# A change to a kernel

A Trainium2 kernel in Tile. Each change is traced through the code before it is run; then its result is given, and at the end why.

## The inputs

From the reference program:

~~~python
D_MODEL = 1024
BATCH = 1
SEQ = 2048
DEPTH = 1
D_MIX = 2 * D_MODEL
D_ATT = D_MIX // 2
ATT_HEAD_DIM = 64
ATT_HEADS = D_ATT // ATT_HEAD_DIM
ATT_STEPS = 128
DILATIONS = (1, 4, 16)
D_SSM = D_MIX - D_ATT
SSM_HEAD_DIM = 64
SSM_HEADS = D_SSM // SSM_HEAD_DIM
SSM_GROUPS = 2
SSM_STATE = 128
CONV_WIDTH = 4
CHUNK = 128
D_CONV = D_SSM + 2 * SSM_GROUPS * SSM_STATE
D_IN_PROJ = 4 * D_ATT + D_SSM + D_CONV + SSM_HEADS
SPLITS = (D_ATT, 2 * D_ATT, 3 * D_ATT, 4 * D_ATT, 4 * D_ATT + D_SSM, 4 * D_ATT + D_SSM + D_CONV)
NORM_EPS = 1e-5
kernel_name = 'hybrid_dilated_attn_ssd_block'
_drawn_inputs = setup_inputs
def setup_inputs(seed: int = 0) -> dict:
    key = jax.random.key(seed)
    ks = jax.random.split(key, 14)
    beta = (8.0 * DEPTH) ** -0.25
    f32 = jnp.float32
    x = jax.random.normal(ks[0], (BATCH, SEQ, D_MODEL), f32)
    col_scale = np.ones((D_IN_PROJ,), np.float32)
    col_scale[2 * D_ATT:3 * D_ATT] = beta
    col_scale[4 * D_ATT + D_SSM:4 * D_ATT + 2 * D_SSM] = beta
    w_in = jax.random.normal(ks[1], (DEPTH, D_MODEL, D_IN_PROJ), f32) * (D_MODEL ** -0.5) * jnp.asarray(col_scale)
    conv_w = jax.random.normal(ks[2], (DEPTH, CONV_WIDTH, D_CONV), f32) * (CONV_WIDTH ** -0.5)
    conv_b = 0.02 * jax.random.normal(ks[3], (DEPTH, D_CONV), f32)
    dt0 = jnp.exp(jax.random.uniform(ks[4], (DEPTH, SSM_HEADS), f32, math.log(1e-3), math.log(1e-1)))
    dt_bias = dt0 + jnp.log(-jnp.expm1(-dt0))
    a_log = jnp.log(jax.random.uniform(ks[5], (DEPTH, SSM_HEADS), f32, 1.0, 16.0))
    d_skip = 1.0 + 0.1 * jax.random.normal(ks[6], (DEPTH, SSM_HEADS), f32)
    att_norm_g = 1.0 + 0.1 * jax.random.normal(ks[7], (DEPTH, D_ATT), f32)
    ssm_norm_g = 1.0 + 0.1 * jax.random.normal(ks[8], (DEPTH, D_SSM), f32)
    w_out = jax.random.normal(ks[9], (DEPTH, D_MIX, D_MODEL), f32) * (D_MIX ** -0.5) * beta
    ln_g = 1.0 + 0.1 * jax.random.normal(ks[10], (DEPTH, D_MODEL), f32)
    ln_b = 0.02 * jax.random.normal(ks[11], (DEPTH, D_MODEL), f32)
    return {'x': x, 'w_in': w_in, 'conv_w': conv_w, 'conv_b': conv_b, 'dt_bias': dt_bias,
            'a_log': a_log, 'd_skip': d_skip, 'att_norm_g': att_norm_g, 'ssm_norm_g': ssm_norm_g,
            'w_out': w_out, 'ln_g': ln_g, 'ln_b': ln_b}
def setup_inputs(seed=0):
    import zlib
    import numpy as np
    out = dict(_drawn_inputs(seed))
    spreads = {}
    factors = {'conv_b': 3.806, 'ln_b': 2.849, 'd_skip': 2.683}
    for name, (base, spread) in spreads.items():
        noise = np.random.default_rng([zlib.crc32(name.encode()), seed]).standard_normal(out[name].shape)
        drawn = base * np.exp(spread * noise) if base else spread * noise
        out[name] = __import__('jax').numpy.asarray(drawn.astype(out[name].dtype))
    for name, factor in factors.items():
        out[name] = (out[name] * factor).astype(out[name].dtype)
    return out
~~~

## The kernel

This version passes the check below. Parts that the changes do not touch are left out, as marked.

~~~python
from contextlib import ExitStack
import numpy as np
import concourse.bass as bass
import concourse.tile as tile
from concourse import mybir
from concourse._compat import with_exitstack
F32 = mybir.dt.float32
F32R = mybir.dt.float32r
AF = mybir.ActivationFunctionType
OP = mybir.AluOpType
PSUM = bass.MemoryType.PSUM
DRAM = bass.MemoryType.DRAM
S = 2048
D = 1024
NR = 16
NJ = 128
BIG = 1.0e30
EPS = 1e-5
RR = [4 * (r % 4) + r // 4 for r in range(NR)]
OPTS = dict(schedule_with_timeline_sim=True)
ALPHA = float(np.float32(2.0 ** 0.25))
@with_exitstack
def hybrid_layer(ctx, tc, xT, xc, w52, wv, convw, convb, dtb, alog, dskp, gcol, wout,
                 lng, lnb, tabs, cst, out):
    nc = tc.nc
    def dap(t, off, ap):
        return bass.AP(tensor=t.tensor, offset=t.offset + off, ap=ap)
    ORDER = [*range(8, 16), *range(8)]
    consts = ctx.enter_context(tc.tile_pool(name="consts", bufs=1))
    dram = ctx.enter_context(tc.tile_pool(name="scr", bufs=1, space=DRAM))
    def dtile(name, shape):
        return dram.tile(shape, F32, name=name, tag=name)
    d_qh = [dtile(f"d_qh{i}", [128, S]) for i in range(8)]
    d_ql = [dtile(f"d_ql{i}", [128, S]) for i in range(8)]
    d_kh = [dtile(f"d_kh{i}", [128, S]) for i in range(8)]
    d_kl = [dtile(f"d_kl{i}", [128, S]) for i in range(8)]
    d_za = [dtile(f"d_za{i}", [128, S]) for i in range(8)]
    d_v = [dtile(f"d_v{d}", [16, 128, D]) for d in range(3)]
    d_wc = dtile("d_wc", [12, 7, 128, 1024])
    d_dt = dtile("d_dt", [128, 16, 16])
    d_xs = [dtile(f"d_xs{g}", [16, 128, 4, 128]) for g in range(2)]
    d_zs = [dtile(f"d_zs{g}", [16, 128, 2, 4, 64]) for g in range(2)]
    d_T = {(p, n): dtile(f"d_T{p}{n}", [2, 128, 4, 512]) for p in range(2)
           for n in ("B11", "B21", "B22", "T1", "T2", "T3", "T4")}
    d_cu = [dtile(f"d_cu{i}", [128, 2, 512]) for i in range(12)]
    d_bc = [dtile(f"d_bc{g}", [128, 16, 2, 128]) for g in range(2)]
# ... lines 47 to 55 stand in the diff
    ident = consts.tile([128, 128], F32, name="ident")
    one = consts.tile([128, 1], F32, name="one")
    nc.gpsimd.memset(one, 1.0)
    epst = consts.tile([128, 1], F32, name="epst")
    nc.gpsimd.memset(epst, EPS)
    gc = consts.tile([128, 16], F32, name="gc")
    gn = consts.tile([128, 16], F32, name="gn")
    def evac(i, o, a):
        if i % 2:
            nc.vector.tensor_copy(o, a)
        else:
            nc.scalar.copy(o, a)
    LEFT = ("B11", "T1", "B21", "T2", "B22", "T4", "T3")
    f2 = lambda a: a.rearrange("p r j -> p (r j)")
    c2 = ctx.enter_context(ExitStack())
    with ExitStack() as c1:
# ... lines 72 to 84 left out
        def sums_part(pool, k, r, c):
            b11, b12, b21, b22 = r[0][:, 0:512], r[0][:, 512:1024], r[1][:, 0:512], r[1][:, 512:1024]
            nm, o, a, b = (("T1", b11, b12, b11), ("T3", b12, b22, b12), ("T2", b22, b22, b11),
                           ("T4", b21, b22, b21))[c]
            nc.vector.tensor_tensor(o, a, b, op=OP.subtract)
            t = pool.tile([128, 2, 512], F32R, name="to", bufs=6)
# ... lines 91 to 131 stand in the diff
            nc.vector.scalar_tensor_tensor(t[:, 1], raw, g, t[:, 0].bitcast(F32), op0=OP.mult, op1=OP.subtract)
            nc.sync.dma_start(d_wo[e][:, :, hf * 512:hf * 512 + 512], t.bitcast(F32))
        with tc.tile_pool(name="ts", bufs=1, reuse_waits="tile") as ts, \
                tc.tile_pool(name="xp", bufs=1, reuse_waits="tile") as xp, \
                tc.tile_pool(name="vp", bufs=1, side="right", reuse_waits="tile") as vp:
            xh, xl = [[None, None] for k in range(8)], [[None, None] for k in range(8)]
# ... lines 138 to 143 left out
            def load_v(pc, k):
                c0, w = COLS[pc]
                vh, vl = [vp.tile([128, 272], F32R, name=f"v{p}{k}")[:, 0:w] for p in "hl"]
                raw = vp.tile([128, 272], F32, name="vraw", bufs=5)[:, 0:w]
                nc.sync.dma_start(raw, wv[:, k, c0:c0 + w])
                nc.scalar.copy(vh, raw)
                nc.gpsimd.tensor_tensor(vl, raw, vh.bitcast(F32), op=OP.subtract)
                vw[k] = (vh, vl)
            def v_mm(ps, pc, r, k):
                s = slice(r % 8 * NJ, r % 8 * NJ + NJ)
# ... lines 154 to 183 left out
            for pc in range(4):
# ... lines 185 to 196 left out
                if pc == 0:
# ... lines 198 to 202 left out
                    nc.sync.dma_start(gc, gcol)
                    nc.vector.tensor_scalar(gn, gc, -1.0, None, op0=OP.mult)
# ... lines 205 to 211 left out
                if pc > 1:
                    for e in range(4 * pc - 8, 4 * pc - 4):
                        raw = ts.tile([128, 1024], F32, name="st", bufs=4)
                        nc.sync.dma_start(raw, wout[e * 128:(e + 1) * 128])
                        for hf in range(2):
                            split_w(e, hf, raw[:, 512 * hf:512 * hf + 512],
                                    ts.tile([128, 2, 512], F32R, name="to", bufs=6))
            nc.sync.dma_start(d_dt.rearrange("j r h -> j (r h)"), dtj)
        wp = c1.enter_context(tc.tile_pool(name="wp", bufs=7, reuse_waits="tile"))
# ... lines 221 to 246 stand in the diff
                def f():
                    T.append([tp.tile([128, 4, 512], F32R, name=f"T{nm}{x}") for x in "hl"])
                    for a, t in enumerate(T[-1]):
                        nc.gpsimd.dma_start(t.rearrange("p k t -> p (k t)"),
                                            d_T[p, nm][a].rearrange("p k t -> p (k t)"))
# ... lines 252 to 269 stand in the diff
                q[nm] = wr.tile([128, 4, 128], F32, name="wr")
                queue.dma_start(q[nm], d_us[h][ct] if out else w52[ct][:, 4 * h:4 * h + 4, :])
            def first():
                q["S1"] = wr.tile([128, 4, 128], F32, name="wr")
                load("A11", ct0, 0)
            if part:
                return q, [lambda: load("A11", ct0, 0), lambda: load("A12", ct0, 1), lambda: load("A22", ct1, 1)]
            return q, [first, lambda: load("A12", ct0, 1), lambda: load("A22", ct1, 1), lambda: load("A21", ct1, 0)]
        SUMS = (1, 3, 4, 6)
        def column_side(q, save=None):
            W = []
            tt = lambda o, a, b, op=OP.subtract: nc.vector.tensor_tensor(q[o], q[a], q[b], op=op)
            def slot():
                W.append(wp.tile([128, 2, 4, 128], F32R, name="w"))
            def two(i, nm):
                t = W[i]
                nc.scalar.copy(t[:, 0], q[nm])
                nc.gpsimd.tensor_tensor(t[:, 1], q[nm], t[:, 0].bitcast(F32), op=OP.subtract)
                if save is not None and i in SUMS:
                    nc.sync.dma_start(d_wc[save, i], t.bitcast(F32).rearrange("p a k c -> p (a k c)"))
            def sums():
                tt("S1", "A21", "A22", OP.add)
                tt("A21", "A11", "A21")
            steps = [[], [slot, lambda: two(0, "A11")], [sums, slot, slot, lambda: two(2, "A12")],
                     [lambda: two(1, "S1")], [lambda: tt("A11", "S1", "A11")],
                     [lambda: tt("A12", "A12", "A11"), slot, lambda: two(3, "A11")],
                     [slot, lambda: two(4, "A12")], [slot, lambda: two(5, "A22")], [slot, lambda: two(6, "A21")]]
            return W, [lambda fs=fs: [f() for f in fs] for fs in steps]
        def column_reload(u, q):
            W = []
            def step(i):
                t = wp.tile([128, 2, 4, 128], F32R, name="w")
                if i in SUMS:
                    nc.gpsimd.dma_start(t.rearrange("p a k c -> p (a k c)"), d_wc[u, i])
                else:
                    nm = {0: "A11", 2: "A12", 5: "A22"}[i]
                    nc.scalar.copy(t[:, 0], q[nm])
                    nc.gpsimd.tensor_tensor(t[:, 1], q[nm], t[:, 0].bitcast(F32), op=OP.subtract)
                W.append(t)
            return W, [lambda: None] + [lambda i=i: step(i) for i in range(7)]
        later, count = {}, [0]
        def after(n, f):
            later.setdefault(count[0] + n, []).append(f)
# ... lines 313 to 316 left out
        def products(W, T, fin, to=None):
            def mm(ps, i, start=True):
                w, (th, tl) = W[i], T[i]
                for k in range(4):
                    nc.tensor.matmul(ps, w[:, 0, k], th[:, k], start=start and k == 0, stop=False,
                                     skip_group_check=not start)
                    nc.tensor.matmul(ps, w[:, 0, k], tl[:, k], start=False, stop=False,
                                     skip_group_check=not start)
                    nc.tensor.matmul(ps, w[:, 1, k], th[:, k], start=False, stop=(k == 3),
                                     skip_group_check=not start)
# ... lines 327 to 330 left out
            def put(ci, q, a, e, op=OP.add):
                if to:
                    v = lambda x: x.rearrange("p (s j) -> p s j", j=NJ)
                    nc.vector.tensor_tensor(to(ci, q), v(a), v(e), op=op)
                else:
                    nc.vector.tensor_tensor(e, a, e, op=op)
                after(1, lambda: fin(ci, q, e))
# ... lines 338 to 341 left out
            mm(pc, 1)
            p5 = keep(pc)
            flush()
            mm(pb, 2)
            put(0, 0, pb, p1)
            flush()
            mm(pa, 3, False)
            u2 = keep(pa)
            flush()
            mm(pc, 4, False)
            put(0, 1, pc, u2)
            flush()
            mm(pd, 5)
            p4 = keep(pd)
            flush()
            mm(pa, 6, False)
            put(1, 1, pa, p5)
            put(1, 0, pa, p4, OP.subtract)
            flush()
        def fin_z(p, i):
            def f(ci, q, e):
                nc.scalar.activation(e, e, AF.Silu)
                s = 512 * (2 * p + q)
                nc.sync.dma_start(d_za[i + ci][:, s:s + 512], e)
            return f
        def fin_qk(p, i, scale):
            dh, dl = (d_kh, d_kl) if scale == 1.0 else (d_qh, d_ql)
            def f(ci, q, e):
                hi = ev.tile([128, 512], F32R, name="ev")
                nc.scalar.activation(hi, e, AF.Copy, scale=scale)
                nc.vector.scalar_tensor_tensor(e, e, scale, hi.bitcast(F32), op0=OP.mult, op1=OP.subtract)
                s = slice(512 * (2 * p + q), 512 * (2 * p + q) + 512)
                nc.sync.dma_start(dh[i + ci][:, s], hi.bitcast(F32))
                nc.sync.dma_start(dl[i + ci][:, s], e)
            return f
        def fin_zs(p, i):
# ... lines 378 to 384 stand in the diff
                    nc.sync.dma_start(dap(d_zs[i // 4], 256 * p + (i % 4 + ci) * 64,
                                          [[512, 128], [128 * 512, 16], [1, 64]]),
                                      t[ci].rearrange("p n r j -> p n (r j)"))
            return f
        def fin_u(i):
            def f(ci, q, e):
                nc.sync.dma_start(d_cu[i + ci][:, q], e)
            return f
        def conv_tile(i, U):
            u = cp.tile([128, 19, NJ], F32, name="U", bufs=2)
            for tb in range(2):
                nc.gpsimd.dma_start(u[:, 3 + tb:19:4, :], d_cu[i][:, tb].rearrange("p (s j) -> p s j", j=NJ))
            nc.gpsimd.dma_start(u[:, 0, 1:NJ], d_cu[i][:, 1, 3 * NJ:4 * NJ - 1])
            nc.gpsimd.memset(u[:, 0:3, 0:1], 0.0)
            U.append(u)
        def conv_fin(i, U):
            def f(ci, q, e):
                nc.vector.tensor_copy(U[ci][:, 1 + q, 1:NJ], U[ci][:, 17 + q, 0:NJ - 1])
                if (ci, q) in ((1, 0), (0, 1)):
                    for n, g in enumerate(conv_steps(U[ci], i + ci)):
                        after((0, 1, 2, 3, 5)[n] + 4 * ci, g)
            return f
        def conv_steps(U, i):
            acc = []
            def first():
                acc.append(cp.tile([128, NR, NJ], F32, name="acc", bufs=1))
                nc.scalar.activation(acc[0], U[:, 0:16, :], AF.Copy, scale=cw[:, i, 0:1])
            def tap(j):
                return lambda: nc.vector.scalar_tensor_tensor(acc[0], U[:, j:j + 16, :], cw[:, i, j:j + 1], acc[0],
                                                              op0=OP.mult, op1=OP.add)
            def last():
                o = U[:, 0:16, :].rearrange("p s j -> p (s j)").rearrange("p (n r j) -> p n r j", r=NR, j=8)
# ... lines 417 to 485 left out
        def copy_v(d, b):
            o = (b % 4 * 512 + b // 4 * 32, 8 * b)[d - 1]
            nc.gpsimd.dma_start(d_v[d][b], dap(d_v[0], o * D, [[128 * D, (4, 16)[d - 1]], [D, (32, 8)[d - 1]], [1, D]]))
# ... lines 489 to 602 left out
        def fin_o(i):
            def f(ci, q, e):
                n = 2 * i + ci
                nc.scalar.activation(e, e, AF.Copy, scale=msq[:, n:n + 1])
                nc.vector.scalar_tensor_tensor(e, X[n, q], ALPHA, e, op0=OP.mult, op1=OP.add)
                nc.sync.dma_start(d_o[n][:, 512 * q:512 * q + 512], e)
                row_load(rows_.index((n, q)) + 2)
# ... lines 610 to 615 left out
        jobs = [(0, x) for x in one_ + conv[4:]]
        jobs += [(1, x) for x in one_ + [conv[4], rest[0], conv[5]] + rest[1:]]
        jobs += [(2, x) for x in rest]
        jobs += [(3, ("o", i)) for i in range(8)]
        base = {"c": 40, "s": 32, "q": 0, "k": 8, "z": 24}
        cts = [(base[k] + i, base[k] + i + 1) if k != "o" else (2 * i, 2 * i + 1) for _, (k, i) in jobs]
        T, steps = token_side(0)
# ... lines 623 to 629 left out
            f()
        for f in prep[4:]:
            f()
        q, steps_ = column_load(*cts[1])
        for f in steps_:
            f()
# ... lines 636 to 642 stand in the diff
            sd = sds.enter_context(tc.tile_pool(name="sd", bufs=1, side="right", reuse_waits="tile"))
            H = [sd.tile([128, 512], F32, name=f"H{g}") for g in range(2)]
            def load(i):
                SSD[i] = ssd_load(*units[i])
            for i, at in enumerate(spots):
                n0 = at - count[0]
                after(n0 - 3, lambda i=i: load(i))
                for d, f in ((0, ssd1), (1, ssd2), (1, ssd3), (3, ssd4), (4, ssd5), (5, ssd6), (6, ssd7), (8, ssd8)):
                    after(n0 + d, lambda i=i, f=f: f(SSD[i]))
            after(n0 + 9, out_plan)
        def out_plan():
            nonlocal qq, xp_
            sds.close()
            qk.append(c2.enter_context(tc.tile_pool(name="qk0", bufs=1, side="right", reuse_waits="tile")))
            qq = c2.enter_context(tc.tile_pool(name="qq", bufs=1, side="right", reuse_waits="tile"))
# ... lines 658 to 670 stand in the diff
        cps, sds = ExitStack(), ExitStack()
        cp = cps.enter_context(tc.tile_pool(name="cpa", bufs=1, side="right", reuse_waits="tile"))
        E = mybir.EngineType
        with tc.manual_schedule(engines={E.PE, E.DVE, E.Activation, E.Pool}):
            sub = ExitStack()
# ... lines 676 to 686 stand in the diff
                nT = T
                if m + 1 < len(jobs):
                    ph2 = jobs[m + 1][0]
                    if ph2 == 2 and ph2 == ph:
                        nW, prep = column_reload(m + 1 - 32, q)
                    else:
                        u = rest.index(jobs[m + 1][1]) if ph2 == 1 and jobs[m + 1][1] in rest[1:] else None
                        nW, prep = column_side(q, u)
                    for j, f in enumerate(prep):
# ... lines 696 to 703 stand in the diff
                        for j in range(7):
                            after(j, steps[j])
                if m + 2 < len(jobs):
                    o = jobs[m + 2][0] == 3
                    q2, steps_ = column_load(*cts[m + 2], nc.scalar, m + 2 > 32 and not o, o)
                    for n, f in zip((3, 4, 6, 7), steps_):
                        after(n, f)
                if 10 < m + 1 < len(jobs) and jobs[m + 1][1][0] == "c":
                    Un = [None]
                    after(6, lambda i=jobs[m + 1][1][1], U=Un: (U.clear(), conv_tile(i, U)))
                to = None
                if kind == "c" and p == 0:
                    fin = fin_u(i)
                elif kind == "c":
                    U, U2 = U2 or [], None
                    if not U:
                        after(0, lambda i=i, U=U: conv_tile(i, U))
                    after(4, lambda i=i, U=U: conv_tile(i + 1, U))
                    to = lambda ci, q, U=U: U[ci][:, 5 + q:19:4, :]
# ... lines 723 to 726 left out
                    fin = fin_o(i)
                elif kind == "z":
                    fin = fin_z(p, i)
                else:
                    fin = fin_qk(p, i, -0.125 if kind == "q" else 1.0)
# ... lines 732 to 745 stand in the diff
                    sub.close()
                    cps.close()
                    cp = cps.enter_context(tc.tile_pool(name="cpb", bufs=1, side="right", reuse_waits="tile"))
            while any(later.values()):
                flush()
    if True:
        qk.append(c2.enter_context(tc.tile_pool(name="qk1", bufs=1, side="right", reuse_waits="tile")))
        stp = c2.enter_context(tc.tile_pool(name="stp", bufs=2, side="right", reuse_waits="tile"))
        cm_ = c2.enter_context(tc.tile_pool(name="cm", bufs=1, side="right", reuse_waits="tile"))
        psN = c2.enter_context(tc.tile_pool(name="psN", bufs=2, space=PSUM, reuse_waits="tile"))
        io = c2.enter_context(tc.tile_pool(name="io", bufs=1, reuse_waits="tile"))
        psS = c2.enter_context(tc.tile_pool(name="psS", bufs=4, space=PSUM, reuse_waits="tile"))
        psT = c2.enter_context(tc.tile_pool(name="psT", bufs=2, space=PSUM, reuse_waits="tile"))
        f4 = lambda a: a.rearrange("p a b j -> p (a b j)")
        def load_pair(pr):
            A = pairs.setdefault(pr, dict(pr=pr, num=[], tab={}, v={}, q={0: []}, k=[]))
            A["st"] = stp.tile([128, 192], F32, name="st")
            return A
        def load_dil(A, d):
            pr = A["pr"]
            tb = A["tab"][d] = io.tile([128, 2, (128, 256, 256)[d]], F32, name=f"tb{d}", bufs=1)
# ... lines 767 to 795 left out
        def scores(A, d, qd, half):
            P = io.tile([128, 2, 2, 256], F32, name="P", bufs=3)
            tab = A["tab"][d]
# ... lines 799 to 836 left out
        def transposes(d, qd, half, P):
            pts = {}
            for which in (0, 1):
# ... lines 840 to 842 left out
                tp = psT.tile([128, 2, 2, 128], F32, name="T")
# ... lines 844 to 850 left out
        def values(A, d, qd, half, pts):
            if half == 0:
                if qd == 0:
                    A["num"].append(cm_.tile([128, NR, NJ], F32, name="num", bufs=6))
                A["N"] = psN.tile([128, 512], F32, name="N")
            nm, num, v = A["N"], A["num"][d], A["v"][d]
# ... lines 857 to 877 left out
        def statistics(A, part):
            pr, st, dst = A["pr"], A["st"], d_st[A["pr"]]
# ... lines 880 to 896 left out
        def weights(A, part):
            m_, s_ = A["cm"][:, :, 0], A["cm"][:, :, 1]
            if part == 0:
                mm = A["mm"] = cm_.tile([128, 32], F32, name="mm")
# ... lines 901 to 905 left out
            mm = A["mm"]
            nc.vector.tensor_tensor(s_, s_, m_, op=OP.mult)
            nc.vector.tensor_tensor(mm, s_[:, 0], s_[:, 1], op=OP.add)
            nc.vector.tensor_tensor(mm, mm, s_[:, 2], op=OP.add)
            nc.vector.reciprocal(mm, mm)
            nc.vector.tensor_tensor(m_, m_, mm[:, None, :].to_broadcast([128, 3, 32]), op=OP.mult)
            chain(A).dma_start(dap(d_wd[A["pr"]], 0, [[32, 128], [2 * S, 3], [1, 32]]), m_)
        def weight_load(A, d):
            wb = cm_.tile([128, NR, NJ], F32, name="wb", bufs=3)
            for h in range(2):
                chain(A).dma_start(f2(wb[64 * h:64 * h + 64]),
                                   dap(d_wd[A["pr"]], (d * 2 + h) * S, [[0, 64], [1, S]]))
            return wb
        def combine(A, d, wb=None):
# ... lines 920 to 923 left out
            pu = lambda a: a.rearrange("p (n r j) -> p r n j", r=NR, j=8)
            acc = A.get("acc")
            if d < 3:
                wb = wb or weight_load(A, d)
                eng.tensor_tensor(wb, A["num"][d], wb, op=OP.mult)
                if d == 2 and last:
                    for i in range(4):
                        u7.append(io.tile([128, 2, 2, 128], F32, name="PT", bufs=4).rearrange("p a b t -> p (a b) t"))
                        o7 = u7[i].rearrange("p n (r j) -> p r n j", j=8)
                        eng.tensor_tensor(o7, pv(wb)[:, :, 4 * i:4 * i + 4], pv(acc)[:, :, 4 * i:4 * i + 4],
                                          op=OP.add)
                    return
                if d:
                    eng.tensor_tensor(wb, wb, acc, op=OP.add)
                A["acc"] = wb
                return
            zt = cm_.tile([128, NR, NJ], F32, name="wb", bufs=3)
            nc.sync.dma_start(f2(zt), d_za[pr])
            u = f2(cm_.tile([128, NR, NJ], F32, name="wb", bufs=3))
# ... lines 943 to 953 stand in the diff
        W, SP, u7, free, os_ = {}, {}, [], [], []
        def big(name, dt=F32R):
            pool, n = ring[name]
            return f2(pool.tile([128, NR, NJ], dt, name=name.split("_")[0], bufs=n))
        def load_w(e, name):
            t = big(name)
            nc.gpsimd.dma_start(t, d_wo[e].rearrange("p a c -> p (a c)"))
            W[e] = t[:, 0:D], t[:, D:2 * D]
        def row():
            return f4(io.tile([128, 2, 2, 256], F32, name="P", bufs=3))
        def part(t, a):
            return t[:, a * D:a * D + D].rearrange("p (c t) -> p c t", t=128)
# ... lines 966 to 972 stand in the diff
        def split(n, last=True):
            u, t, c = raw[n], SP[n], slice(0, 8 if last else 7)
            if last:
                nc.vector.tensor_copy(u[:, 7, :], u7[n // 4][:, n % 4])
            nc.scalar.copy(part(t, 0)[:, c], u[:, c])
            nc.vector.tensor_tensor(part(t, 1)[:, c], u[:, c], part(t, 0)[:, c].bitcast(F32), op=OP.subtract)
        def squares(n):
# ... lines 980 to 982 left out
            nc.vector.tensor_reduce(sr[n // 4 % 2][:, n % 4], u.rearrange("p c t -> p t c"), axis=mybir.AxisListType.X, op=OP.add)
        def residual_load(n, queue=nc.sync):
            o = O[n] = os_[n // 2][:, n % 2 * D:n % 2 * D + D] if n < 4 else O.pop(n - 4)
            queue.dma_start(o, d_o[n])
        F = 4
        raw, parts = {}, []
        UT = ["num", "num", "qp"]
        banks = [("S", psS), ("S", psS), ("S", psS), ("S", psS), ("T", psT), ("T", psT)]
        def bank():
            name, pool = banks[0]
            banks.append(banks.pop(0))
            return pool.tile([128, 512], F32, name=name)
        def mm(ps, hf, lhs, es, first, last):
            s = slice(hf * 512, hf * 512 + 512)
            for e in es:
                wh, wl = [w[:, s] for w in W[e]]
                uh, ul = lhs(e)
                nc.tensor.matmul(ps, uh, wh, start=(first and e == es[0]), stop=False)
                nc.tensor.matmul(ps, uh, wl, start=False, stop=False)
                nc.tensor.matmul(ps, ul, wh, start=False, stop=(last and e == es[-1]))
        def mean_square(n):
            pn = psN.tile([128, 512], F32, name="N")
            nc.tensor.matmul(pn[:, 0:1], sr[n // 4 % 2][:, n % 4], one, start=True, stop=(n >= F))
            if n < F:
                nc.tensor.matmul(pn[:, 0:1], q7[:, n], one, start=False, stop=True)
            return pn
# ... lines 1009 to 1019 stand in the diff
            for hf in range(2):
                nc.scalar.copy(parts[n][:, hf * 512:hf * 512 + 512], pss[hf])
# ... lines 1022 to 1029 stand in the diff
            pss = []
            for hf in range(2):
                pss.append(bank())
                mm(pss[hf], hf, lambda e: (part(t, 0)[:, e, :], part(t, 1)[:, e, :]), range(8), True, True)
                if hf == 0:
                    pn = mean_square(n)
            free.append(t)
            return pss, pn
        def add(n, pss, pn):
            r = small[:, 8 * n:8 * n + 1]
            nc.scalar.activation(r, pn[:, 0:1], AF.Sqrt, bias=epst, scale=1.0 / D)
            if n < F:
                for hf in range(2):
                    s = slice(hf * 512, hf * 512 + 512)
                    nc.vector.tensor_tensor(parts[n][:, s], pss[hf], parts[n][:, s], op=OP.add)
                pss = [parts[n][:, 0:512], parts[n][:, 512:D]]
            nc.vector.reciprocal(r, r)
            o = O[n]
            for hf in range(2):
                s = slice(hf * 512, hf * 512 + 512)
                nc.vector.scalar_tensor_tensor(o[:, s], pss[hf], r, o[:, s], op0=OP.mult, op1=OP.add)
        def norm(n):
            o = O[n]
            stt = small[:, 128 + 12 * (n % 2):140 + 12 * (n % 2)].rearrange("p (h c) -> p h c", h=2)
            for hf in range(2):
                nc.vector.bn_stats(stt[:, hf], o[:, hf * 512:hf * 512 + 512])
            mv = small[:, 8 * n + 2:8 * n + 4]
            nc.vector.bn_aggr(mv, stt)
# ... lines 1058 to 1061 left out
            if n == 15:
                for s in (slice(0, 512), slice(512, D)):
                    nc.vector.scalar_tensor_tensor(o[:, s], o[:, s], mv[:, 0:1], lg[:, s], op0=OP.subtract,
                                                   op1=OP.mult)
# ... lines 1066 to 1068 left out
            nm = small[:, 8 * n + 5:8 * n + 6]
# ... lines 1070 to 1074 left out
        def gate(d, eng):
            num = f2(pairs[7]["num"][d])
            eng.tensor_tensor(num, num, zt7, op=OP.mult)
# ... lines 1078 to 1082 left out
        with tc.manual_schedule(engines={E.PE, E.DVE, E.Activation, E.Pool}):
            for i in range(len(todo) + TA + 1):
                if i < len(todo):
                    pr, d, qd, half = todo[i]
                    if i == 0:
                        load_pair(0)
                        for k in range(3):
                            load_dil(pairs[0], k)
                        permute(pairs[0], 1)
                    if (d, qd, half) == (0, 0, 0):
                        permute(pairs[pr], 2)
                    if (d, qd, half) == (2, 0, 0) and pr < 7:
                        permute(pairs[pr + 1], 1)
                    pts[i] = scores(pairs[pr], d, qd, half)
# ... lines 1097 to 1099 left out
                if i > TA:
                    pr, d, qd, half = todo[i - TA - 1]
                    values(pairs[pr], d, qd, half, pts.pop(i - TA - 1))
                    if (d, qd, half) == (1, 3, 1):
                        statistics(pairs[pr], 0)
                    if (d, qd, half) == (2, 3, 1):
                        statistics(pairs[pr], 1)
                        gather(pairs[pr])
                    at = d, qd, half
                    if pr and at[:2] == (0, 2 if pr == 7 else 3):
# ... lines 1110 to 1116 stand in the diff
                        if at == (0, 3, 1):
                            pairs[pr + 1] = load_pair(pr + 1)
                        if at == (1, 0, 0):
                            load_qk(pairs[pr + 1])
                        if (qd, half) == (3, 1) and d < 2:
                            load_dil(pairs[pr + 1], d)
                    elif at == (0, 0, 1):
                        for e, name in enumerate(("kh_0", "kl_0")):
                            load_w(e, name)
                    elif at == (1, 0, 0):
                        for e, name in enumerate(("qh", "ql", "v"), 2):
                            load_w(e, name)
                        zt7 = big("num", F32)
                        nc.gpsimd.dma_start(zt7, d_za[7])
                    elif at == (1, 3, 0):
# ... lines 1132 to 1135 left out
                    elif at == (1, 3, 1):
                        load_w(7, "v")
                    elif at == (2, 0, 0):
                        fetch_parts(1)
                        fetch_early(1)
                    elif at == (2, 1, 0):
                        gate(0, nc.gpsimd)
                    if pr and at == (0, 3, 1):
                        load_dil(pairs[pr], 2)
            A = pairs[7]
# ... lines 1146 to 1178 left out
            e7 = big("wb").rearrange("p (a n t) -> p a n t", n=4, t=128)
# ... lines 1180 to 1240 left out
    A = {}
# ... lines 1242 to 1259 left out
def kernel(**inputs):
# ... lines 1261 to 1264 left out
    args = [nc.dram_tensor(n, a.shape, mybir.dt.from_np(a.dtype), kind="ExternalInput").ap()
            for n, a in arrays.items()]
    args.append(nc.dram_tensor("out_0_dram", (S, D), F32, kind="ExternalOutput").ap())
# ... lines 1268 to 1272 left out
~~~

## The check

Each version is built for the chip and then run in the instruction-level simulator with its race detector on. The run must end, and the outputs must be finite and agree with the reference within bounds. A version can fail by a data race, a semaphore race, a deadlock, NaN or inf, wrong values, a read of memory that it has not written, or a refusal by the build. The simulator fills memory that was never written with NaN and refuses most reads of bytes that still belong to an earlier tile. Tile gives a tile its slot at its first write; tiles of one tag take their slots in the order in which the code first writes them, while other ready work may be reordered; a deadlock over slots is found when the kernel is built.

## Change 1, to the kernel above

~~~diff
--- before.py
+++ after.py
@@ -47,9 +47,9 @@
     d_cs = dtile("d_cs", [256, 128])
     d_us = [dtile(f"d_us{g}", [16, 128, 4, 128]) for g in range(2)]
     d_wo = dtile("d_wo", [8, 128, 2, D])
-    d_U = {n: dtile(f"d_U{n}", [2, 128, 4, 512]) for n in ("B11", "B21", "B22", "T1", "T2", "T3", "T4")}
+    d_U = {n: dtile(f"d_U{n}", [128, 4, 512]) for n in ("B11", "B21", "B22", "T1", "T2", "T3", "T4")}
     d_o = dtile("d_o", [16, 128, D])
-    d_uh = dtile("d_uh", [3, 128, 2, 7, 128])
+    d_uh = dtile("d_uh", [3, 128, 2, 6, 128])
     d_ua = dtile("d_ua", [16, 128, 7, 128])
     d_st = [dtile(f"d_st{i}", [3, 4, S]) for i in range(8)]
     d_wd = [dtile(f"d_wd{i}", [3, 2, S]) for i in range(8)]
@@ -91,41 +91,28 @@
             nc.scalar.copy(t[:, 0], o)
             nc.vector.tensor_tensor(t[:, 1], o, t[:, 0].bitcast(F32), op=OP.subtract)
             nc.sync.dma_start(dap(d_T[0, nm], k * 512, [[2048, 128], [128 * 2048, 2], [1, 512]]), t.bitcast(F32))
-        def in_steps(c, dst, k, name, o, bufs, queue, make=None, gain=None):
-            put = lambda n, f: later.setdefault(n, []).append(f)
-            t = []
-            def high():
-                t.append(sums.tile([128, 2, 512], F32R, name=name, bufs=bufs))
-                if gain is None:
-                    nc.scalar.copy(t[0][:, 0], o())
-                else:
-                    nc.scalar.activation(t[0][:, 0], o(), AF.Copy, scale=gain)
-            def low():
-                h = t[0][:, 0].bitcast(F32)
-                if gain is None:
-                    nc.vector.tensor_tensor(t[0][:, 1], o(), h, op=OP.subtract)
-                else:
-                    nc.vector.scalar_tensor_tensor(t[0][:, 1], o(), gain, h, op0=OP.mult, op1=OP.subtract)
-            def store():
-                queue.dma_start(dap(dst, k * 512, [[2048, 128], [128 * 2048, 2], [1, 512]]), t[0].bitcast(F32))
-            if make:
-                put(c, make)
-            put(c + 1, high)
-            put(c + 2, low)
-            put(c + 3, store)
+        put = lambda n, f: later.setdefault(n, []).append(f)
         def token_sums(k, b):
             R = {}
-            put = lambda n, f: later.setdefault(n, []).append(f)
             def load(nm, h, q):
                 R[nm] = sums.tile([128, 512], F32, name="st", bufs=5)
                 kk = k + 4 * h
                 nc.sync.dma_start(R[nm], xT[kk * 128:(kk + 1) * 128, 1024 + 512 * q:1536 + 512 * q])
-            for n, x in ((-7, ("11", 0, 0)), (-5, ("12", 0, 1)), (-4, ("22", 1, 1)), (-3, ("21", 1, 0))):
+            for n, x in ((-7, ("11", 0, 0)), (-3, ("12", 0, 1)), (-2, ("22", 1, 1)), (0, ("21", 1, 0))):
                 put(max(b + n, 0), lambda x=x: load(*x))
             for c, (nm, o, a, d) in enumerate((("T1", "11", "12", "11"), ("T3", "12", "22", "12"),
                                                ("T2", "22", "22", "11"), ("T4", "21", "22", "21"))):
-                in_steps(b + c, d_T[1, nm], k, "to", lambda o=o: R[o], 3, nc.sync,
-                         lambda o=o, a=a, d=d: nc.vector.tensor_tensor(R[o], R[a], R[d], op=OP.subtract))
+                t = []
+                def high(o=o, t=t):
+                    t.append(sums.tile([128, 2, 512], F32R, name="to", bufs=2))
+                    nc.scalar.copy(t[0][:, 0], R[o])
+                def low(o=o, t=t, nm=nm):
+                    nc.vector.tensor_tensor(t[0][:, 1], R[o], t[0][:, 0].bitcast(F32), op=OP.subtract)
+                    nc.sync.dma_start(dap(d_T[1, nm], k * 512, [[2048, 128], [128 * 2048, 2], [1, 512]]),
+                                      t[0].bitcast(F32))
+                put(b + 2 * c, lambda o=o, a=a, d=d: nc.vector.tensor_tensor(R[o], R[a], R[d], op=OP.subtract))
+                put(b + 2 * c + 1, high)
+                put(b + 2 * c + 2, low)
         def split_w(e, hf, raw, t):
             g = gc[:, e:e + 1]
             nc.scalar.activation(t[:, 0], raw, AF.Copy, scale=g)
@@ -221,26 +208,32 @@
         wr = c1.enter_context(tc.tile_pool(name="wr", bufs=7, reuse_waits="tile"))
         tp = c1.enter_context(tc.tile_pool(name="tp", bufs=1, reuse_waits="tile"))
         ev = c1.enter_context(tc.tile_pool(name="ev", bufs=6, reuse_waits="tile"))
-        def output_side(k, at, at_load):
+        def output_side(k, b, at_load):
             R = {}
             col = lambda a, h: a[:, 8 + k + 4 * h:9 + k + 4 * h]
+            def tile_(nm):
+                R[nm] = sums.tile([128, 512], F32, name="wo", bufs=13)
+                return R[nm]
             def load():
                 for nm, h, c in (("11", 0, 0), ("22", 1, 1), ("21", 1, 0), ("12", 0, 1)):
-                    R[nm] = sums.tile([128, 512], F32, name="woraw", bufs=8)
                     e = 8 + k + 4 * h
-                    nc.sync.dma_start(R[nm], wout[e * 128:e * 128 + 128, c * 512:c * 512 + 512])
-            later.setdefault(at_load, []).append(load)
-            stt = nc.vector.scalar_tensor_tensor
-            for c, (nm, o, make, gain) in enumerate((
-                    ("B11", "11", None, col(gc, 0)),
-                    ("B22", "22", lambda: nc.scalar.activation(R["22"], R["22"], AF.Copy, scale=col(gc, 1)), None),
-                    ("B21", "21", None, col(gc, 1)),
-                    ("T1", "11", lambda: nc.vector.tensor_tensor(R["11"], R["12"], R["11"], op=OP.subtract),
-                     col(gc, 0)),
-                    ("T3", "12", lambda: stt(R["12"], R["12"], col(gn, 0), R["22"], op0=OP.mult, op1=OP.add), None),
-                    ("T2", "22", lambda: stt(R["22"], R["11"], col(gn, 0), R["22"], op0=OP.mult, op1=OP.add), None),
-                    ("T4", "21", lambda: stt(R["21"], R["21"], col(gn, 1), R["22"], op0=OP.mult, op1=OP.add), None))):
-                in_steps(at(c), d_U[nm], k, "wot", lambda o=o: R[o], 4, nc.gpsimd, make, gain)
+                    nc.sync.dma_start(tile_(nm), wout[e * 128:e * 128 + 128, c * 512:c * 512 + 512])
+            def item(nm, make):
+                def f():
+                    make(tile_(nm))
+                    nc.sync.dma_start(d_U[nm][:, k], R[nm])
+                return f
+            act, stt, tt = nc.scalar.activation, nc.vector.scalar_tensor_tensor, nc.vector.tensor_tensor
+            put(at_load, load)
+            for n, nm, make in (
+                    (0, "B11", lambda o: act(o, R["11"], AF.Copy, scale=col(gc, 0))),
+                    (0, "B22", lambda o: act(o, R["22"], AF.Copy, scale=col(gc, 1))),
+                    (1, "B21", lambda o: act(o, R["21"], AF.Copy, scale=col(gc, 1))),
+                    (2, "T1", lambda o: stt(o, R["12"], col(gc, 0), R["B11"], op0=OP.mult, op1=OP.subtract)),
+                    (3, "T3", lambda o: stt(o, R["12"], col(gn, 0), R["B22"], op0=OP.mult, op1=OP.add)),
+                    (3, "T2", lambda o: tt(o, R["B22"], R["T1"], op=OP.subtract)),
+                    (4, "T4", lambda o: tt(o, R["T2"], R["B21"], op=OP.subtract))):
+                put(b + n, item(nm, make))
         def token_side(p):
             T = []
             def step(nm):
@@ -252,18 +245,25 @@
                 return f
             return T, [step(nm) for nm in LEFT]
         def output_load():
-            T = []
-            def step(i):
-                nm = LEFT[i]
-                if i < 2:
-                    pool = (qk[0], qq)[i]
-                    T.append([pool.tile([128, NR, NJ], F32R, name="kq"[i] + x).rearrange(
-                        "p (k r) j -> p k (r j)", k=4) for x in "hl"])
+            T, stage = [None] * 7, {}
+            def load(i):
+                stage[i] = qq.tile([128, NR, NJ], F32, name="q" + "hl"[i % 2], bufs=1).rearrange(
+                    "p (k r) j -> p k (r j)", k=4)
+                nc.scalar.dma_start(stage[i].rearrange("p k t -> p (k t)"), d_U[LEFT[i]].rearrange("p k t -> p (k t)"))
+            def high(i):
+                if i:
+                    T[i] = [tp.tile([128, 4, 512], F32R, name=f"T{LEFT[i - 1]}{x}") for x in "hl"]
                 else:
-                    T.append([tp.tile([128, 4, 512], F32R, name=f"T{LEFT[i - 2]}{x}") for x in "hl"])
-                for a, t in enumerate(T[-1]):
-                    nc.gpsimd.dma_start(t.rearrange("p k t -> p (k t)"), d_U[nm][a].rearrange("p k t -> p (k t)"))
-            return T, [lambda i=i: step(i) for i in range(7)]
+                    T[i] = [qk[0].tile([128, NR, NJ], F32R, name="k" + x).rearrange("p (k r) j -> p k (r j)", k=4)
+                            for x in "hl"]
+                for h in range(2):
+                    nc.scalar.copy(T[i][0][:, 2 * h:2 * h + 2], stage[i][:, 2 * h:2 * h + 2])
+            def low(i):
+                for h in range(2):
+                    s = slice(2 * h, 2 * h + 2)
+                    (nc.gpsimd if i in (2, 5) else nc.vector).tensor_tensor(
+                        T[i][1][:, s], stage[i][:, s], T[i][0][:, s].bitcast(F32), op=OP.subtract)
+            return T, load, high, low
         def column_load(ct0, ct1, queue=nc.gpsimd, part=False, out=False):
             q = {}
             def load(nm, ct, h):
@@ -378,7 +378,7 @@
             t = {}
             def f(ci, q, e):
                 if ci not in t:
-                    t[ci] = cp.tile([128, 16, 8, 8], F32, name="ez", bufs=1)
+                    t[ci] = cp.tile([128, 16, 8, 8], F32, name="ez", bufs=2)
                 nc.scalar.activation(t[ci][:, :, 4 * q:4 * q + 4].rearrange("p n r j -> p r n j"),
                                      e.rearrange("p (r n j) -> p r n j", r=4, j=8), AF.Silu)
                 if q != ci:
@@ -636,7 +636,7 @@
         units = [(n, g) for n in range(16) for g in range(2)]
         spots = [7 * 23 + 4 * i for i in range(32)]
         SSD, sd, H, qk, qq, xp_, q2, U2, Un = {}, None, None, [], None, None, None, None, None
-        oT, osteps = output_load()
+        oT, o_load, o_high, o_low = output_load()
         def ssd_plan():
             nonlocal sd, H
             cps.close()
@@ -658,13 +658,22 @@
             xp_ = c1.enter_context(tc.tile_pool(name="xr", bufs=1, side="right", reuse_waits="tile"))
             row_load(0)
             row_load(1)
-            osteps[0]()
-            osteps[1]()
-        pairs = {}
-        def load_qk(A):
+            n0 = 7 * 43
+            for i in range(7):
+                c = n0 + 3 * i // 2 if i else n0 - 4
+                put(c, lambda i=i: o_high(i))
+                put(c + 1, lambda i=i: o_low(i))
+                if i < 5:
+                    put(c + 1, lambda i=i: o_load(i + 2))
+            o_load(0)
+            o_load(1)
+        pairs = {0: dict(pr=0, num=[], tab={}, v={}, q={0: []}, k=[])}
+        def load_qk(A, only=None):
             pr = A["pr"]
             for x, src, to in (("qh", d_qh, A["q"][0]), ("kh", d_kh, A["k"]),
                                ("ql", d_ql, A["q"][0]), ("kl", d_kl, A["k"])):
+                if only not in (None, "qk".index(x[0])):
+                    continue
                 t = (qq if x[0] == "q" else qk[pr % 2]).tile([128, NR, NJ], F32R, name=x, bufs=1)
                 nc.gpsimd.dma_start(f2(t), src[pr])
                 to.append(t)
@@ -676,11 +685,10 @@
             dps = decays(sub.enter_context(tc.tile_pool(name="dtp", bufs=1, side="right", reuse_waits="tile")))
             next(dps)
             for k in range(4):
-                token_sums(k, 7 + 7 * k)
-                at = lambda c, k=k: 37 + (7 * k + c) * 30 // 28
-                output_side(k, at, 35 if k < 2 else 37 + (7 * k - 1) * 30 // 28 - 4)
+                token_sums(k, 7 + 8 * k)
+                output_side(k, (45, 50, 58, 63)[k], (42, 42, 55, 55)[k])
             for j in range(32):
-                later.setdefault(4 * j + (3 if j < 13 else 25), []).append(lambda j=j: copy_v(1 + j // 16, j % 16))
+                put(7 * 45 + 3 + 5 * j // 4, lambda j=j: copy_v(1 + j // 16, j % 16))
             sums = sub.enter_context(tc.tile_pool(name="sums", bufs=1, side="right", reuse_waits="tile"))
             for m, (ph, (kind, i)) in enumerate(jobs):
                 p = ph % 2
@@ -696,8 +704,6 @@
                         after(j, f)
                     if ph2 == 3 and ph2 != ph:
                         nT = oT
-                        for j in range(5):
-                            after(j, osteps[j + 2])
                         after(0, rms)
                     elif ph2 != ph:
                         nT, steps = token_side(ph2 % 2)
@@ -732,14 +738,15 @@
                 if m == 22:
                     after(3, ssd_plan)
                 if m + 1 == len(jobs):
-                    pairs[0] = dict(pr=0, num=[], tab={}, v={}, q={0: []}, k=[])
-                    after(1, lambda: load_qk(pairs[0]))
+                    later[count[0]].insert(0, lambda: load_qk(pairs[0], 1))
+                if m + 2 == len(jobs):
+                    after(0, lambda: load_qk(pairs[0], 0))
                 U2, Un = Un, None
                 products(W, T, fin, to)
                 W, T, q = nW, nT, q2
                 if m in (1, 2, 3):
                     next(dps, None)
-                if m == 4:
+                if m == 5:
                     sub.close()
                     sums = sub.enter_context(tc.tile_pool(name="wo", bufs=1, side="right", reuse_waits="tile"))
                 if m == 9:
@@ -943,11 +950,11 @@
             eng.tensor_tensor(pu(u), pv(acc), pv(zt), op=OP.mult)
             nc.sync.dma_start(dap(d_ua, pr * 128, [[7 * 128, 128], [128 * 7 * 128, 16], [1, 128]]),
                               u.rearrange("p (n t) -> p n t", t=128))
-            t, u = cm_.tile([128, 2, 3, 128], F32R, name="uh", bufs=1), u.rearrange("p (n t) -> p n t", t=128)[:, 0:3]
+            t, u = A["uh"], u = cm_.tile([128, 2, 3, 128], F32R, name="uh", bufs=1), u.rearrange("p (n t) -> p n t", t=128)[:, 0:3]
             eng.tensor_copy(t[:, 0], u)
             eng.tensor_tensor(t[:, 1], u, t[:, 0].bitcast(F32), op=OP.subtract)
-            for a in range(2):
-                nc.sync.dma_start(dap(d_uh, (a * 7 + pr) * 128, [[14 * 128, 128], [128 * 14 * 128, 3], [1, 128]]),
+            for a in range(2 if pr < 6 else 0):
+                nc.sync.dma_start(dap(d_uh, (a * 6 + pr) * 128, [[12 * 128, 128], [128 * 12 * 128, 3], [1, 128]]),
                                   t[:, a].bitcast(F32))
         ring = {"qh": (qq, 1), "ql": (qq, 1), "qp": (io, 4), "v": (io, 3), "num": (cm_, 6), "wb": (cm_, 3)}
         ring.update({f"k{p}_{i}": (qk[i], 1) for p in "hl" for i in range(2)})
@@ -966,7 +973,7 @@
         def fetch_parts(n):
             SP[n] = free.pop(0) if len(free) else big(UT.pop(0))
         def fetch_early(n):
-            nc.gpsimd.dma_start(SP[n].rearrange("p (a c t) -> p a c t", a=2, t=128)[:, :, 0:7], d_uh[n])
+            nc.gpsimd.dma_start(SP[n].rearrange("p (a c t) -> p a c t", a=2, t=128)[:, :, 0:6], d_uh[n])
         def fetch_raw(n, queue=nc.sync):
             u = raw[n] = row().rearrange("p (c t) -> p c t", t=128)
             queue.dma_start(u[:, 0:7], d_ua[n])
@@ -1009,11 +1016,9 @@
         def product_early(n):
             t = SP.pop(n)
             pss = [bank(), bank()]
-            lhs = lambda e: (part(t, 0)[:, e, :], part(t, 1)[:, e, :])
             for hf in range(2):
-                mm(pss[hf], hf, lhs, range(6), True, False)
-            for hf in range(2):
-                mm(pss[hf], hf, lhs, [6], False, True)
+                mm(pss[hf], hf, lambda e: (part(t, 0)[:, e, :], part(t, 1)[:, e, :]), range(7 if n == 3 else 6),
+                   True, True)
             free.append(t)
             return pss
         def keep_early(n, pss):
@@ -1022,8 +1027,10 @@
         def product_last(n):
             pn = mean_square(n)
             pss = [bank(), bank()]
+            two = pairs[6]["uh"], e7
             for hf in range(2):
-                mm(pss[hf], hf, lambda e: (e7[:, 0, n], e7[:, 1, n]), [7], True, True)
+                mm(pss[hf], hf, lambda e: (two[e - 6][:, 0, n], two[e - 6][:, 1, n]), [7] if n == 3 else [6, 7],
+                   True, True)
             return pss, pn
         def product(n):
             t = SP.pop(n)
@@ -1110,7 +1117,7 @@
                         weights(pairs[pr - 1], half)
                     step = ((1, 0, 0), (1, 1, 0), (1, 3, 0), (2, 2, 0))
                     if pr == 7:
-                        step = ((0, 3, 0), (1, 0, 0), (1, 1, 0), (1, 2, 0))
+                        step = ((1, 0, 1), (1, 1, 0), (1, 2, 0), (1, 3, 1))
                     if pr and at in step:
                         combine(pairs[pr - 1], step.index(at))
                     if pr < 7:
~~~

### Trace

**1. Hunks in order.**
- DRAM: `d_U` becomes `[128, 4, 512]` per name; `d_uh` holds 6 pairs.
- `in_steps` goes; `put` is shared. `token_sums` has new load times, steps two apart, tag "to" at 2 slots.
- `output_side` uses one tag "wo" with 13 slots and stores unsplit sums.
- `output_load` returns load, high and low; stages use qq tags "qh"/"ql", and T uses qk[0] and tp.
- "ez" goes to 2 slots.
- `out_plan` schedules the new steps; `load_qk` takes `only`; `pairs[0]` is made early.
- `copy_v`, the pool swap (m == 5) and pair 0's loads move.
- `combine` keeps `A["uh"]`; the early and late products, and pair 6's combine times, change.

**2. The clock.** `products` shows six flushes after the left-out lines, and the constants (`7 * 23`, `7 * 43`) fit seven per job. `flush` itself is left out; `after(0, ...)` only works if it pops the current key before counting up. Phases have 10, 22, 12 and 8 jobs, which fits `m + 1 - 32`. So job m covers 7m to 7m+6, phase 3 starts at m = 44 (308), and the last job is m = 51 (357).

**3. Do the four "st" tiles survive in `token_sums`?** With b = 7: loads at 0, 4, 5, 7; the subtracts run at 7, 9, 11, 13, each with high one later and low two later. T3 overwrites R["12"] at 9, after T1 read it at 7. T2 reads T1 in R["11"] at 11. T4 reads R["22"] at 13. Five slots: the next k loads "11" at b+1 (fifth slot), "12" at b+5 (old "12", low at b+4), "22" at b+6 (old "11", last read b+4), "21" at b+8 (old "22", last read b+6). The one after takes old "21" at b+9, low at b+8. Every reuse follows its last reader in code. "to" with 2 slots: the third high at b+5 follows the first store at b+2. The default arguments `o=o, t=t, nm=nm` bind each trip.

**4. Does the pool close too soon?** k = 3 has b = 31, and its last low and store fall at 39. `if m == 5: sub.close()` runs at count 42. `next(dps, None)` ends at m = 3. The output loads at 42 then see the new `sums`. The last item is at 63 + 4 = 67, before the m == 9 close at 70. Timing holds.

**5. Does the 13-slot "wo" ring wait on itself?** First writes: k0 and k1 loads (8) at 42; k0 B11, B22, B21, T1, T3 take slots 9 to 13. T2 takes k0 "11" (last read at 45), T4 takes k0 "22" (45). k1: B11 and B22 have k0 "21" (46) and "12" (48) at the latest. B21 has k1 "11", read at 50, at the latest. T2 has k1 "12", read by T3 just ahead of it in the list at 53, at the latest. For T4, k0 B11 is read out as well. For the k2 and k3 loads at 55, k0 B22, B21, T1, T3, T2, T4 and k1 B11, B22 are done with too, all finished by 54. k3 at 63 repeats k1's pattern. No item needs a slot whose reader is emitted later.

**6. Are the sums the same numbers?** T1 was g0(w12 − w11) and is now g0·w12 − B11. T3 = B22 − g0·w12. T2 = B22 − T1. T4 = T2 − B21, formerly T2 − g1·w21. Equal up to rounding. `d_U[nm][:, k]` is [128, 512], matching the tile. The split now happens after the load, from the same fp32 value.

**7. Output T tiles.** `out_plan` runs at 285 + 9 = 294, so all its `put` keys lie ahead. Highs: 297, 302, 304, 305, 307, 308, 310; each low one later.
- i = 0 fills qk[0].
- i = 1 takes tag TB11, read last by product 0 of job 43, before flush 301.
- i = 4 takes TT2 at 307; its product 3 was emitted before flush 304.
- i = 6 takes TT4 at 310; job 43 ended at 307.

Consumers in job 44: product i precedes flush 308 + i. T[4] low is at 308 and T[5] at 308 and 309, before products 4 and 5; T[6] at 310 and 311, before product 6. T[3] is ready at 306. T stays one list, so `nT = oT` sees the fills.

**8. Stages.** Two tags, one slot each. load(2) at 298 is put after low(0) at 298. load(6) at 308 follows low(4) in the same list. load(5) at 306 follows low(3). The ACT queue holds load(i+2) until low(i) finishes on DVE or Pool; that low waits for an earlier ACT copy and stage DMA and, from i = 1 on, for the job 43 product that reads the old T tile, emitted before it. No cycle. The Pool lows (i = 2, 5) touch SBUF only, so the Trainium skill's ban on GpSimd in PSUM is not met.

**9. `later[count[0]].insert(0, ...)`: can the key be missing?** At m = 51 the key is 357. Job 50's last `put(1, 0, ...)` ran at count 356 and did `after(1, ...)`, so the key exists. The k load reuses qk[0], read last as T[0] by product 0 of job 51. Lines 338 to 341 are left out, but product 0 must precede product 1 and the shown flush order puts it ahead of the first flush. The q load at 350 follows the stages' last use at 311. `"qk".index(x[0])` selects q for 0 and k for 1. `setdefault` in `load_pair` keeps the early dictionary.

**10. `copy_v`** runs at 318 to 318 + 38 = 356, before the loop ends and before any `load_dil`.

**11. The chained assignment.** `t, u = A["uh"], u = tile, slice` evaluates the right side once with the old u, then binds both target lists. Legal; t is the tile.

**12. `d_uh` strides.** Offset (a·6 + pr)·128, partition step 12·128, row step 128·12·128 match `[3, 128, 2, 6, 128]`; pair 6 stores nothing. `fetch_early` reads columns 0 to 5, all from pairs below 6. For n < 3, early takes 0–5 and late takes 6, 7; n = 3 takes 0–6 and 7. `two[0][:, 0, n]` has n ≤ 2, in range of 3. Start and stop flags lie on the first and last matmul of each group.

**13. Who still holds "uh"?** One slot; pair 7 goes out through u7 (`if d == 2 and last`), so no later tile evicts pair 6's.

**14. Moved combines in pair 7.** "num" ring of 6: pair 7's n0, n1 and `zt7` take pair 5's slots. The next takers, at (1,3,0) (lines left out) or (2,0,0), take pair 6's n0, n1, n2, combined at (1,0,1), (1,1,0), (1,2,0). "wb": c3 at (1,3,1) takes slots of c0 and c1, both read out. d_ua for pair 6 is now stored at (1,3,1); where `fetch_raw` is called is left out, though its rows use the scores' "P" tag.

**15. Space.** "ez" adds 4 KiB; sums falls from 22 to 18 KiB and wo from 32 to 26. In cpb "ez" adds 4 KiB with sub closed; the total cannot be formed.

**16. Weighing.** No fault follows from the printed lines. The riskiest new access is `product_last` reading `pairs[6]["uh"]`; it is closed by the combine at (1,3,1) and the absence of a later "uh" tile. The remaining doubt is in the left-out fetch lines and the cpb space. A pass is expected.

Verdict before the run: it passes the check (chance of passing: 85 in 100).

### Result

The version passed the check.

## Why change 1 passed

A near version produced NaN or inf:

~~~text
NonfiniteError: d_v1_101 has 262144 nan elements, 100%
~~~

From that version to this one:

~~~diff
--- before.py
+++ after.py
@@ -688,4 +688,6 @@
                 token_sums(k, 7 + 8 * k)
                 output_side(k, (45, 50, 58, 63)[k], (42, 42, 55, 55)[k])
+            for j in range(32):
+                put(7 * 45 + 3 + 5 * j // 4, lambda j=j: copy_v(1 + j // 16, j % 16))
             sums = sub.enter_context(tc.tile_pool(name="sums", bufs=1, side="right", reuse_waits="tile"))
             for m, (ph, (kind, i)) in enumerate(jobs):
~~~

The easiest break is the write of `d_v[1]` and `d_v[2]`, which only `copy_v` makes in the printed lines. The change deletes the old queueing (`4 * j + (3 if j < 13 else 25)`) and must queue all 32 copies again. It does so with `put(7 * 45 + 3 + 5 * j // 4, ...)`. `1 + j // 16` gives d = 1 for j = 0 to 15 and d = 2 for j = 16 to 31, and `j % 16` names each block once. The keys run from 318 to 356, inside the 52 jobs. `while any(later.values())` drains what is left before the attention section, whose printed `load_dil` calls come later.

The near version differs in just these two lines. Without them `copy_v` is defined but never queued. The message says `d_v1_101 has 262144 nan elements, 100%`. That count equals 16·128·128, one eighth of the tile's 16·128·1024, so it is likely the 128 columns of one pair; the reading lines are left out.

The deciding rule is the simulator's: memory never written holds NaN. Tile orders a read behind the earlier writes in the code and supplies none that is missing. On a chip the same read would return whatever the DRAM held (not run).

The trace in hindsight. The forecast was right. Step 10 decided it: the copies run "at 318 to 318 + 38 = 356", and 5·31 // 4 is 38. That step is thin: it gives the times only and does not check that d and b cover every block, which they do (16 blocks for each of two d). The recounts of the clock, the 13-slot ring, the output tiles, the space figures and the `d_uh` strides agree with the code. Steps 2, 9 and 14 lean on left-out lines and say so; steps 14 and 15 left the `d_ua` reads and the cpb space open. The pass settles that the space fits and that no fault the check detects arises there; the chip stays not run.

To carry over. When a change deletes a loop that queues deferred copies and queues them again elsewhere, check that the new loop covers every destination block and that its last key still falls before the first reader.
